# A change to a kernel

A Trainium2 kernel in raw Bass. Each change is traced through the code before it is run; then its result is given, and at the end why.

## The inputs

From the reference program:

~~~python
D_MODEL = 1024
BATCH = 1
SEQ = 256
DEPTH = 2
CHUNK = 64
D_MIX = 1024
GROUP_W = 256
HEAD_DIM = 64
A_Q_HEADS = 4
A_KV_HEADS = 2
A_WINDOW = 128
A_BACK = A_WINDOW // CHUNK - 1
POOL_WINDOWS = (2, 4, 8, 16)
POOL_CH = GROUP_W // len(POOL_WINDOWS)
C_HEADS = 4
C_BACK = 8
REL_CLIP = 128
RG_BLOCKS = 4
RG_BS = GROUP_W // RG_BLOCKS
CONV_W = 4
RG_C = 8.0
D_FF = 3584
N_EXPERTS = 8
TOP_K = 2
MOE_BLOCK = 256
N_DENSE = (DEPTH + 1) // 2
N_MOE = DEPTH // 2
EPS = 1e-6
NEG_INF = -1e30
IN_SPLITS = (A_Q_HEADS * HEAD_DIM, A_KV_HEADS * HEAD_DIM, A_KV_HEADS * HEAD_DIM,
             GROUP_W,
             C_HEADS * HEAD_DIM, C_HEADS * HEAD_DIM, C_HEADS * HEAD_DIM,
             GROUP_W, GROUP_W)
D_IN = 2048
kernel_name = 'hybrid_streaming_head_group_block'
_drawn_inputs = setup_inputs
def setup_inputs(seed: int = 0) -> dict:
    key = jax.random.key(seed)
    ks = jax.random.split(key, 32)
    f32 = jnp.float32
    nrm = lambda k, shape, sc: jax.random.normal(k, shape, f32) * sc
    u = jax.random.uniform(ks[16], (DEPTH, GROUP_W), f32, minval=0.9, maxval=0.999)
    sbase = u ** (1.0 / RG_C)
    rg_lambda = jnp.log(sbase) - jnp.log1p(-sbase)
    return {
        'x': nrm(ks[0], (BATCH, SEQ, D_MODEL), 1.0),
        'norm_mix_pre': 1.0 + nrm(ks[1], (DEPTH, D_MODEL), 0.05),
        'w_in': nrm(ks[2], (DEPTH, D_MODEL, D_IN), D_MODEL ** -0.5),
        'attn_sinks': nrm(ks[3], (DEPTH, A_Q_HEADS), 0.5),
        'pool_w': nrm(ks[4], (DEPTH, len(POOL_WINDOWS), POOL_CH, POOL_CH), POOL_CH ** -0.5),
        'pool_scale': 1.0 + nrm(ks[5], (DEPTH, GROUP_W), 0.1),
        'rel_bias': nrm(ks[6], (DEPTH, C_HEADS, 2 * REL_CLIP + 1), 0.1),
        'conv_w': nrm(ks[7], (DEPTH, CONV_W, GROUP_W), CONV_W ** -0.5),
        'conv_b': nrm(ks[8], (DEPTH, GROUP_W), 0.01),
        'rg_w_a': nrm(ks[9], (DEPTH, RG_BLOCKS, RG_BS, RG_BS), RG_BS ** -0.5),
        'rg_b_a': nrm(ks[10], (DEPTH, GROUP_W), 0.01),
        'rg_w_x': nrm(ks[11], (DEPTH, RG_BLOCKS, RG_BS, RG_BS), RG_BS ** -0.5),
        'rg_b_x': nrm(ks[12], (DEPTH, GROUP_W), 0.01),
        'rg_lambda': rg_lambda,
        'w_out': nrm(ks[13], (DEPTH, D_MIX, D_MODEL), D_MIX ** -0.5),
        'norm_mix_post': 1.0 + nrm(ks[14], (DEPTH, D_MODEL), 0.05),
        'norm_ffn_pre': 1.0 + nrm(ks[15], (DEPTH, D_MODEL), 0.05),
        'norm_ffn_post': 1.0 + nrm(ks[17], (DEPTH, D_MODEL), 0.05),
        'ffn_w_gate': nrm(ks[18], (N_DENSE, D_MODEL, D_FF), D_MODEL ** -0.5),
        'ffn_w_up': nrm(ks[19], (N_DENSE, D_MODEL, D_FF), D_MODEL ** -0.5),
        'ffn_w_down': nrm(ks[20], (N_DENSE, D_FF, D_MODEL), D_FF ** -0.5),
        'router_w': nrm(ks[21], (N_MOE, D_MODEL, N_EXPERTS), D_MODEL ** -0.5),
        'moe_w_gate': nrm(ks[22], (N_MOE, N_EXPERTS, D_MODEL, D_FF), D_MODEL ** -0.5),
        'moe_w_up': nrm(ks[23], (N_MOE, N_EXPERTS, D_MODEL, D_FF), D_MODEL ** -0.5),
        'moe_w_down': nrm(ks[24], (N_MOE, N_EXPERTS, D_FF, D_MODEL), D_FF ** -0.5),
    }
def setup_inputs(seed=0):
    import zlib
    import numpy as np
    out = dict(_drawn_inputs(seed))
    spreads = {}
    factors = {'attn_sinks': 8.0, 'rg_b_a': 2.991, 'rg_b_x': 8.0}
    for name, (base, spread) in spreads.items():
        noise = np.random.default_rng([zlib.crc32(name.encode()), seed]).standard_normal(out[name].shape)
        drawn = base * np.exp(spread * noise) if base else spread * noise
        out[name] = __import__('jax').numpy.asarray(drawn.astype(out[name].dtype))
    for name, factor in factors.items():
        out[name] = (out[name] * factor).astype(out[name].dtype)
    return out
~~~

## The kernel

This version passes the check below. Parts that the changes do not touch are left out, as marked.

~~~python
import concourse.bass as bass
from concourse import mybir
F32 = mybir.dt.float32
F32R = mybir.dt.float32r
BF16 = mybir.dt.bfloat16
I32 = mybir.dt.int32
ALU = mybir.AluOpType
ACT = mybir.ActivationFunctionType
AX = mybir.AxisListType
P = 128
S = 256
TT = S // P
D = 1024
KT = D // P
FF = 3584
FB = FF // 512
# ... lines 17 to 22 left out
UNIT = 2048
NRING = 7
NHI = 6
LEAD = 5
AHEAD = 3
MOE_UNITS = 6 * FB
# ... lines 29 to 47 left out
NSTATIC = len(STATIC)
LAYER_AT = [0, len(MIX_UNITS) + MOE_UNITS]
FFN0_AT = len(MIX_UNITS)
def loads(u, slot):
    return sum(1 for n in range(u + 1) if n % NRING == slot)
def moe_slot(m):
    order = [(NSTATIC + s) % NRING for s in range(3)] + list(range(NRING, 2 * NRING))
    order += [(NSTATIC + s) % NRING for s in range(3, NRING)]
    return order[m % (2 * NRING)]
def build(nc, A, out):
    base = -(-nc.sbuf_base // 64) * 64
    place = [base]
    def sb(name, shape, dt=F32, at=None):
        size = 2 if dt == BF16 else 4
        for n in shape[1:]:
            size *= n
        off = place[0] if at is None else at
        if at is None:
            place[0] += -(-size // 32) * 32
        return nc.alloc_sbuf_tensor_at(name, shape, dt, offset=off)
    ring_a = sb("ring_a", [P, NRING, UNIT])
    ring_a_lo = sb("ring_a_lo", [P, NRING, UNIT], F32R, at=base)
    mix_base = place[0]
    ring_b = sb("ring_b", [P, NRING, UNIT])
    ring_b_lo = sb("ring_b_lo", [P, NRING, UNIT], F32R, at=mix_base)
    mix_end = place[0]
    w_hi = sb("w_hi", [P, NHI, UNIT], F32R)
    x_at = place[0]
    x = sb("x", [P, TT, D])
# ... lines 77 to 81 left out
    xn = sb("xn", [P, TT, D])
    gpost_at = place[0]
    gpost = sb("gpost", [P, D])
    s_at = place[0]
    s_buf = sb("s_buf", [P, 512])
    t_buf = sb("t_buf", [P, 512])
# ... lines 88 to 94 stand in the diff
    taken_m = sb("taken_m", [P, TT, NE], BF16, at=s_at + 1536)
    gpre = sb("gpre", [P, D], at=gpre_at)
    vrows = sb("vrows", [V_ROWS, P], at=gpost_at)
    vec = sb("vec", [P, V_ROWS])
    ident = sb("ident", [P, P])
    iota_row = sb("iota_row", [P, P])
# ... lines 101 to 103 left out
    small = sb("small", [P, 64])
# ... lines 105 to 136 left out
    late_at = mix_end - 4 * UNIT
# ... lines 138 to 142 left out
    relrow = sb("relrow", [8, RELW], at=gpost_at + 1024)
    sil = sb("sil", [P, 4, S], at=ffn_at)
    hid = sb("hid", [P, 4, S], at=ffn_at + 4096)
    hid_hi = [sb(f"hid_hi{a}", [P, 4, S], F32R, at=ffn_at + 8192 + 4096 * a) for a in range(2)]
    hid_lo = [sb(f"hid_lo{a}", [P, 4, S], F32R, at=ffn_at + 16384 + 4096 * a) for a in range(2)]
    assert ffn_at + 24576 <= mix_end
    xg_hi, xg_lo = h_hi[:, 0:KT * P], h_lo[:, 0:KT * P]
# ... lines 150 to 163 stand in the diff
    slot_row = sb("slot_row", [P, 1], I32, at=gpre_at + 960)
    last_row = sb("last_row", [P, 4], I32, at=gpre_at + 992)
    iota_e = rt[:, 288:296]
    desc_e = rt[:, 296:304]
    decay_pos, decay_neg = rt[:, 304:308], rt[:, 308:312]
    eps_sum = rt[:, 312:313]
    ones_row = pick[0:1, 0, :]
    warm_cells = rt[:, 313:324]
# ... lines 172 to 177 stand in the diff
    rel_pad = nc.dram_tensor("rel_pad", (8, RELW), F32, kind="Internal").ap()
    def sem(name):
        return nc.alloc_semaphore(name)
    slot_in = [sem(f"slot_in{i}") for i in range(2 * NRING)]
# ... lines 182 to 196 left out
    acc_done = sem("acc_done")
# ... lines 198 to 258 left out
    post_root = sem("post_root")
    x_done = sem("x_done")
    weighed = sem("weighed")
# ... lines 262 to 265 left out
    hid_lo_done = sem("hid_lo_done")
# ... lines 267 to 276 left out
    y_evac = sem("y_evac")
    p_done = sem("p_done")
    pg_done = sem("pg_done")
    gather_ps = sem("gather_ps")
    xg_hi_done = sem("xg_hi_done")
    xg_lo_done = sem("xg_lo_done")
# ... lines 283 to 289 stand in the diff
        kind, a, b = unit
        if kind == "win":
            return A["w_in"][l, a]
        if kind == "wout":
# ... lines 294 to 296 left out
        return A[f"moe_w_{kind}"][bass.ds(e, 1), a, b].rearrange("o p c -> (o p) c")
    def load_unit(eng, s, l, unit, e=None):
        eng.dma_start(slot_ap(s), unit_src(l, unit, e)).then_inc(slot_in[s], 16)
    def ring_lo(s):
        return ring_a_lo[:, s, :] if s < NRING else ring_b_lo[:, s - NRING, :]
# ... lines 302 to 319 left out
    def _(sp):
        sp.dma_start(x[:, 0, :], A["x"][0, 0:P, :]).then_inc(x_in[0], 16)
        for n, (l, unit) in enumerate(STATIC):
            if n == 0:
                src = unit_src(l, unit)
                sp.dma_start(ring_a[:, 0, 0:UNIT // 2], src[:, 0:UNIT // 2]).then_inc(half_in, 16)
                sp.dma_start(ring_a[:, 0, UNIT // 2:UNIT], src[:, UNIT // 2:UNIT]).then_inc(slot_in[0], 16)
                continue
            if n >= NRING:
                sp.wait_ge(unit_used, n - NRING + 1)
            load_unit(sp, n % NRING, l, unit)
        def expert(i, e, first):
            for m, unit in enumerate(FFN_UNITS):
                s = moe_slot(m)
                if first and m < 2 * NRING:
                    if s < NRING:
                        last = max(n for n in range(NSTATIC) if n % NRING == s)
                        sp.wait_ge(unit_used, last + 1)
                    else:
                        sp.wait_ge(sc_ps["c"], 6)
                        sp.wait_ge(pv_ps["a"], 2)
                        sp.wait_ge(pool_ps, 2)
                        sp.wait_ge(yd_done, 2)
                        if s == 2 * NRING - 1:
                            sp.wait_ge(pv_ps["c"], 2)
                else:
                    sp.wait_ge(unit_used, NSTATIC + MOE_UNITS * i + m - 2 * NRING + 1)
                load_unit(sp, s, 1, unit, e)
                if m == Y_STORE_AT:
                    sp.wait_ge(y_evac, i + 1)
                    rows = slice(0, P) if first else bass.ds(i * P, P)
                    sp.dma_start(y_rows[rows, :], y_slots[:, :]).then_inc(y_wr, 16)
        expert(0, 0, True)
        with sp.Fori(1, NE) as i:
            expert(i, i, False)
        n_pass = load_passes(sp)
        with sp.If(n_pass > NE):
            with sp.Fori(NE, n_pass) as i:
                e = sp.value_load(ev[0:1, bass.ds(i - (NE - 1), 1)], **ev_range)
                expert(i, e, False)
        for q in range(4):
            t, c = q // 2, 512 * (q % 2)
            sp.wait_ge(x_done, 13 + q)
            sp.dma_start(out[0, t * P:t * P + P, c:c + 512], x[:, t, c:c + 512]).then_inc(out_done, 16)
        sp.wait_ge(out_done, 64)
    @block.gpsimd
    def _(gp):
        steps = [0]
        def step(ins):
            steps[0] += 1
            ins.then_inc(pool_step, 1)
            gp.wait_ge(pool_step, steps[0])
        def diag(t, value, mult, pattern):
            step(gp.memset(t[:, :], 0.0))
            step(gp.affine_select(out=t[:, :], in_=t[:, :], compare_op=ALU.not_equal, fill=1.0, base=value,
                                  pattern=pattern, channel_multiplier=mult))
        diag(ident, 0, 1, [[-1, P]])
# ... lines 377 to 398 left out
        gp.dma_start(small[:, 0:8], A["attn_sinks"].rearrange("l h -> (l h)").partition_broadcast(P)).then_inc(params_in, 16)
        for t, c, w in ((0, 0, 2), (0, 64, 4), (1, 0, 8), (1, 64, 16)):
            step(gp.memset(invw[c:c + 64, t, :], 1.0 / w))
        step(gp.iota(invw[:, :, 0:16], pattern=[[0, 2], [1, 16]], base=1, channel_multiplier=0,
# ... lines 403 to 420 left out
        step(gp.iota(iota_e, pattern=[[1, NE]], base=0, channel_multiplier=0, allow_small_or_imprecise_dtypes=True))
        step(gp.iota(desc_e, pattern=[[-1, NE]], base=NE, channel_multiplier=0, allow_small_or_imprecise_dtypes=True))
        gp.engine_nop().then_inc(consts, 1)
        gp.wait_ge(rel_out, 16)
        gp.dma_start(hankel[:, :, :], bass.AP(rel_pad.tensor, 1, [[1, P], [RELW, 8], [1, S]])).then_inc(hankel_in, 16)
        W = S + 16
        for l in range(2):
            if l == 1:
                gp.wait_ge(x_done, 8)
# ... lines 430 to 432 left out
            step(gp.tensor_tensor(win_a[:, :, 1:W], pin[:, :, 1:W], pin[:, :, 0:W - 1], ALU.add))
            step(gp.tensor_tensor(win_b[:, :, 2:W], win_a[:, :, 2:W], win_a[:, :, 0:W - 2], ALU.add))
            step(gp.tensor_copy(win_b[0:64, 0, :], win_a[0:64, 0, :]))
            step(gp.tensor_tensor(win_a[:, 1, 4:W], win_b[:, 1, 4:W], win_b[:, 1, 0:W - 4], ALU.add))
            step(gp.tensor_copy(win_b[0:64, 1, :], win_a[0:64, 1, :]))
            step(gp.tensor_tensor(win_b[64:P, 1, 8:W], win_a[64:P, 1, 8:W], win_a[64:P, 1, 0:W - 8], ALU.add))
# ... lines 439 to 441 left out
            gp.tensor_tensor(pd[:, :, :], pd[:, :, :], pin[:, :, 16:W], ALU.subtract).then_inc(pool_ready, 1)
# ... lines 443 to 445 left out
        gp.affine_select(out=tri[:, :], in_=tri[:, :], compare_op=ALU.is_gt, fill=0.0, base=0,
                         pattern=[[1, P]], channel_multiplier=-1).then_inc(consts, 1)
        gp.iota(token_id[:, :, :], pattern=[[P, TT], [0, 2]], base=0, channel_multiplier=1,
                allow_small_or_imprecise_dtypes=True).then_inc(token_ids, 1)
        n_pass = load_passes(gp)
        last_pass = load_last(gp)
        with gp.Fori(0, last_pass) as i:
            gp.wait_ge(idx_done, i + 1)
            gp.sem_inc(row_seen, 1)
            gp.indirect_dma_start(xg_rows[:, :], None, h_rows[:, :],
                                  bass.IndirectOffsetOnAxis(ap=slot_row[:, 0:1], axis=0)).then_inc(xg_in, 16)
        gp.wait_ge(y_wr, 16 * n_pass + Y_BASE)
        gp.wait_ge(unit_used, NSTATIC + MOE_UNITS * last_pass + MOE_UNITS - 2 * NRING + TT)
        gp.sem_inc(row_seen, 1)
        gp.wait_ge(last_idx, 1)
        for t in range(TT):
            for c in range(2):
# ... lines 463 to 468 stand in the diff
        def hi(u, slot=None, uses=None, buf=None):
            slot = u % NRING if slot is None else slot
            buf = u % NHI if buf is None else buf
            act.wait_ge(slot_in[slot], 16 * (loads(u, slot) if uses is None else uses))
            if not isinstance(u, int) or u >= NHI:
                act.wait_ge(unit_used, u - NHI + 1)
            nc.scalar.activation(w_hi[:, buf, :], slot_ap(slot), ACT.Copy).then_inc(hi_done, 1)
        def hi_half(b):
            c = slice(UNIT // 2 * b, UNIT // 2 * (b + 1))
# ... lines 478 to 481 left out
            nc.scalar.activation(w_hi[:, 0, c], ring_a[:, 0, c], ACT.Copy).then_inc(half_hi if b == 0 else hi_done, 1)
        def hi_moe(i, m):
            s = moe_slot(m)
            before = loads(NSTATIC - 1, s) if s < NRING else 0
            per = MOE_UNITS // (2 * NRING)
            hi(NSTATIC + MOE_UNITS * i + m, slot=s, uses=before + per * i + m // (2 * NRING) + 1,
               buf=(NSTATIC + m) % NHI)
# ... lines 489 to 496 left out
        def warm(func):
            warmed[0] += 1
            nc.scalar.activation(warm_cells[:, warmed[0] - 1:warmed[0]], eps_sum, func)
        def post_square(n, q, src, junk, ready):
            ready(q)
            if q > 1:
                act.wait_ge(post_ssq, 4 * n + q - 1)
            nc.scalar.activation(junk(q), src(q), ACT.Square, accum_out=small[:, 12 + q:13 + q]).then_inc(post_ssq, 1)
        def post_rooted(n, t):
            act.wait_ge(post_ms, 2 * n + t + 1)
            act.wait_ge(post_ssq, 4 * n + 2 * t + 2)
            nc.scalar.activation(small[:, 16 + t:17 + t], small[:, 13 + 2 * t:14 + 2 * t], ACT.Sqrt, scale=1.0 / D,
                                 bias=post_part[:, t:t + 1]).then_inc(post_root, 1)
        def pre_square(n, q):
            t = q // 2
            sl = slice(512 * (q % 2), 512 * (q % 2) + 512)
            if n == 0:
                act.wait_ge(x_in[t], 16)
            else:
                act.wait_ge(x_done, 4 * (n - 1) + q + 1)
            nc.scalar.activation(xn[:, t, sl], x[:, t, sl], ACT.Square, accum_out=small[:, 8 + q:9 + q]).then_inc(ssq, 1)
# ... lines 518 to 522 left out
        def h_evac(n, q):
            act.wait_ge(ht_ps, 4 * n + q + 1)
            nc.scalar.activation(h_part(h_hi, q), part(bank[4 + q]), ACT.Copy).then_inc(ht_hi, 1)
# ... lines 526 to 550 left out
        def k_evac(l):
            act.wait_ge(k_turn, l + 1)
            nc.scalar.activation(k_a[:, :], bank[4][:, 0:S], ACT.Copy).then_inc(k_out, 1)
        def exps(l, kind):
# ... lines 555 to 566 left out
            if kind == "a":
                act.wait_ge(sink_done, l + 1)
                nc.scalar.activation(small[:, 52:60], small[:, 52:60], ACT.Exp).then_inc(exp_done[kind], 1)
        def pt_evac(l, kind):
# ... lines 571 to 573 left out
            for b in range(3):
                act.wait_ge(pt_ps[kind], 3 * l + b + 1)
                nc.scalar.activation(probs_t[:, b, :], bk[b][:, :], ACT.Copy).then_inc(pt_out[kind], 1)
        def y_evac_hi(l, kind):
# ... lines 578 to 580 left out
            nc.scalar.activation(h_hi[:, k * S:(k + 2) * S], bank[2][:, :], ACT.Copy).then_inc(y_hi[kind], 1)
# ... lines 582 to 588 left out
        def next_post(n):
            if n:
                act.wait_ge(x_done, 4 * n)
            act.dma_start(gpost[:, :], posts[n].partition_broadcast(P)).then_inc(gpost_in, 16)
        def block_end(last, n, early, late):
            def ready(q):
                if q < 3:
                    act.wait_ge(y_ps, 3 * n + q + 1)
                else:
                    act.wait_ge(unit_used, last + 1)
# ... lines 599 to 636 left out
        for l in range(2):
# ... lines 638 to 641 left out
            for q in range(5):
# ... lines 643 to 646 left out
                if l == 0 and q == 2:
                    act.wait_ge(lam_abs, 1)
                    nc.scalar.activation(small[:, 60:64], small[:, 60:64], ACT.Exp, scale=-1.0).then_inc(lam_exp, 1)
# ... lines 650 to 677 left out
            nc.scalar.activation(th[:, :, :], th[:, :, :], ACT.Sqrt).then_inc(mult_done, 1)
# ... lines 679 to 696 left out
            for j in range(FB):
# ... lines 698 to 715 left out
                if j > 1:
                    act.wait_ge(unit_used, f0 + FFN_AT["down", j - 2, 1] + 1)
                nc.scalar.activation(hid_hi[j % 2][:, :, :], hid[:, :, :], ACT.Copy).then_inc(hid_hi_done, 1)
# ... lines 719 to 722 left out
        warm(ACT.Exp)
        def y_out(i):
            act.wait_ge(unit_used, NSTATIC + MOE_UNITS * i)
            act.wait_ge(y_wr, 16 * i + Y_BASE)
            for a in range(2):
                r = nc.scalar.activation(y_slots[:, 512 * a:512 * a + 512], bank[2 + a][:, :], ACT.Copy)
            r.then_inc(y_evac, 1)
        def xg_evac(i):
            for b in range(2):
                act.wait_ge(gather_ps, 2 * i + b + 1)
                nc.scalar.activation(xg_hi[:, 512 * b:512 * b + 512], bank[5 + b][:, :], ACT.Copy).then_inc(xg_hi_done, 1)
        def mh_evac(i, j):
            act.wait_ge(t_done, FB * i + j + 1)
            nc.scalar.activation(mh_hi[j % 2], bank[4][:, :], ACT.Copy).then_inc(hid_hi_done, 1)
        def one_pass(i, last):
            done = LEAD
            y_out(i)
            for j in range(FB):
# ... lines 741 to 744 left out
                act.wait_ge(unit_used, NSTATIC + MOE_UNITS * i + at + 1)
                act.wait_ge(h_done, FB * (i + 1) + j)
                nc.scalar.activation(sm_buf[:, :], bank[0][:, :], ACT.Silu).then_inc(silu_done, 1)
                if j > 0:
                    mh_evac(i, j - 1)
            for m in range(done, MOE_UNITS - 1):
                hi_moe(i, m)
            if not last:
                xg_evac(i + 1)
            hi_moe(i, MOE_UNITS - 1)
            if last:
                free = NSTATIC + MOE_UNITS * i + MOE_UNITS - 2 * NRING
                act.wait_ge(unit_used, free + 3)
                act.dma_start(glast[:, :], A["norm_ffn_post"][1].partition_broadcast(P)).then_inc(glast_in, 16)
            if last:
                mh_evac(i, FB - 1)
                for t in range(TT):
# ... lines 762 to 767 stand in the diff
                    hi_moe(i + 1, m)
        xg_evac(0)
        act.wait_ge(gate_arg, 1)
        nc.scalar.activation(gate_e, gate_e, ACT.Exp).then_inc(gate_exp, 1)
        warm(ACT.Silu)
        hi_moe(0, LEAD - 1)
        act.wait_ge(y_zero, 1)
        one_pass(0, False)
        n_pass = load_passes(act)
        last_pass = load_last(act)
# ... lines 778 to 789 stand in the diff
    def _(dve):
        steps = [0]
        def step(ins):
            steps[0] += 1
            ins.then_inc(dve_step, 1)
            dve.wait_ge(dve_step, steps[0])
        V = nc.vector
        next_lo = [0]
        def lo(u, slot=None, buf=None):
            slot = u % NRING if slot is None else slot
            buf = u % NHI if buf is None else buf
            dve.wait_ge(hi_done, u + 1)
            V.tensor_tensor(ring_lo(slot), slot_ap(slot), w_hi[:, buf, :], ALU.subtract).then_inc(lo_done, 1)
        def lo_half(b):
            c = slice(UNIT // 2 * b, UNIT // 2 * (b + 1))
            dve.wait_ge(half_hi if b == 0 else hi_done, 1)
            V.tensor_tensor(ring_a_lo[:, 0, c], ring_a[:, 0, c], w_hi[:, 0, c], ALU.subtract)\
                .then_inc(half_lo if b == 0 else lo_done, 1)
        def lo_moe(i, m):
            lo(NSTATIC + MOE_UNITS * i + m, slot=moe_slot(m), buf=(NSTATIC + m) % NHI)
# ... lines 810 to 816 left out
        t_bufs = (t_buf, s_buf)
        def h_low(n, q):
            dve.wait_ge(ht_hi, 4 * n + q + 1)
            V.tensor_tensor(h_part(h_lo, q), part(bank[4 + q]), h_part(h_hi, q), ALU.subtract).then_inc(ht_lo, 1)
        def block_norms(n, scale, pre, early=None, late=None):
            def mean_part(dst, src, sem_in, count, sem_out):
                dve.wait_ge(sem_in, count)
                V.tensor_scalar(dst, src, 1.0 / D, EPS, ALU.mult, ALU.add).then_inc(sem_out, 1)
            def post_mean(t):
                mean_part(post_part[:, t:t + 1], small[:, 12 + 2 * t:13 + 2 * t], post_ssq, 4 * n + 2 * t + 1, post_ms)
            def pre_mean(t):
                mean_part(pre_part[:, t:t + 1], small[:, 8 + 2 * t:9 + 2 * t], ssq, 4 * pre + 2 * t + 1, ms)
            def inverse(t, at, sem_in, count):
# ... lines 830 to 841 stand in the diff
                t, c = q // 2, slice(512 * (q % 2), 512 * (q % 2) + 512)
                dve.wait_ge(weighed, 4 * n + q + 1)
                V.scalar_tensor_tensor(x[:, t, c], buf(q)[:, :], small[:, 16 + t:17 + t], x[:, t, c], ALU.mult, ALU.add)\
                    .then_inc(x_done, 1)
            def apply(q):
                t, c = q // 2, slice(512 * (q % 2), 512 * (q % 2) + 512)
                g = bank[2 + q % 2][:, :] if n is None else gpre[:, c]
                V.scalar_tensor_tensor(xn[:, t, c], x[:, t, c], small[:, 18 + t:19 + t], g, ALU.mult, ALU.mult)\
                    .then_inc(xn_done, 1)
            def post(t):
                inverse(t, 16, post_root, 2 * n + t + 1)
                update(2 * t)
                update(2 * t + 1)
            def pre_scale(t):
# ... lines 856 to 858 left out
                if n is not None:
                    dve.wait_ge(x_done, 4 * n + 2 * t + 2)
# ... lines 861 to 875 left out
                apply(3)
                h_low(0, 2)
                h_low(0, 3)
                next_lo[0] = 1
# ... lines 880 to 888 stand in the diff
                post(1)
            else:
                post_mean(0)
                weigh(0)
                weigh(1)
                post(0)
# ... lines 895 to 902 left out
                post(1)
# ... lines 904 to 908 left out
        def nmaxes(l, kind):
            bk = [bank[5], bank[6], bank[7]] if kind == "a" else [bank[0], bank[1], bank[3]]
            o = 20 if kind == "a" else 36
            for done, b in enumerate((1, 2, 0)):
# ... lines 913 to 915 left out
                r = V.tensor_reduce(small[:, at:at + n], bk[b][:, :].rearrange("p (h k) -> p h k", h=n), AX.X, ALU.max,
# ... lines 917 to 921 left out
            sink = small[:, 4 * l:4 * l + 4]
            for t in range(TT):
                m = small[:, o + 4 * t:o + 4 * t + 4]
# ... lines 925 to 971 left out
        for l in range(2):
            u0 = LAYER_AT[l]
            if l == 0:
# ... lines 975 to 979 left out
                V.tensor_tensor(small[:, 60:64], lam, dy, ALU.max).then_inc(lam_abs, 1)
# ... lines 981 to 985 left out
                V.reciprocal(invw[:, :, 0:16], invw[:, :, 0:16]).then_inc(invw_done, 1)
# ... lines 987 to 1015 left out
            V.scalar_tensor_tensor(th[:, :, :], gr[:, :, :], 1.0, th[:, :, :], ALU.add, ALU.mult).then_inc(m2_done, 1)
# ... lines 1017 to 1027 left out
            for t in range(2):
                sl = slice((2 + t) * S, (3 + t) * S)
# ... lines 1030 to 1038 left out
            sl = slice(6 * S, 8 * S)
            gdf = gd[:, :, :].rearrange("p a s -> p (a s)")
            step(V.tensor_copy(h_hi[:, sl], gdf))
            V.tensor_tensor(h_lo[:, sl], gdf, h_hi[:, sl], ALU.subtract).then_inc(yd_done, 1)
# ... lines 1043 to 1052 left out
            for j in range(FB):
                at = FFN_AT["up", j, 1]
                if j == 1:
# ... lines 1056 to 1060 left out
                    r.then_inc(hid_lo_done, 1)
# ... lines 1062 to 1064 left out
                if j > 0:
                    dve.wait_ge(hid_lo_done, j)
# ... lines 1067 to 1075 left out
                V.tensor_tensor(hid_lo[j % 2][:, :, :], hid[:, :, :], hid_hi[j % 2][:, :, :], ALU.subtract).then_inc(hid_lo_done, 1)
# ... lines 1077 to 1087 left out
        stab = rt[:, 96:120].rearrange("p (t c) -> p t c", t=TT)
        gtab = rt[:, 120:144].rearrange("p (t c) -> p t c", t=TT)
# ... lines 1090 to 1103 left out
        for t in range(TT):
            other, own = (lg[:, t, :].unsqueeze(a).to_broadcast([P, NE, NE]) for a in (1, 2))
            V.tensor_tensor(match[:, t, :, 0:NE], other, own, ALU.is_gt)
            r = V.tensor_tensor(match[:, t, :, NE:2 * NE], other, own, ALU.is_equal)
# ... lines 1108 to 1111 left out
        step(V.tensor_reduce(sel, match[:, :, :, :], AX.X, ALU.add))
        V.tensor_scalar(taken_m[:, :, :], sel, 1.5, None, ALU.is_lt).then_inc(taken, 1)
        V.tensor_scalar(eq, sel, 1.5, NO_SLOT, ALU.is_gt, ALU.mult)
        V.tensor_scalar(oh1, sel, 0.0, None, ALU.is_equal)
        V.tensor_scalar(oh2, sel, 1.0, None, ALU.is_equal)
        V.memset(stab, NO_SLOT)
        step(V.memset(gtab, 0.0))
        dve.wait_ge(rank_ps, 1)
        step(V.tensor_tensor(stab[:, :, 0:NE], eq, bank[7][:, 0:TT * NE].rearrange("p (t e) -> p t e", t=TT), ALU.add))
        for t in range(TT):
            r = V.tensor_scalar(pick[:, t, :], iota_row[:, :], stab[:, t, 0:1], None, ALU.is_equal)
# ... lines 1123 to 1125 left out
        def picks(i):
            for t in range(TT):
                r = V.tensor_scalar(pick[:, t, :], iota_row[:, :], stab[:, t, bass.ds(i, 1)], None, ALU.is_equal)
            r.then_inc(p_done, 1)
        def xg_lows(i):
            for b in range(2):
# ... lines 1132 to 1142 stand in the diff
        def one_pass(i, last):
            done = LEAD
            for j in range(FB):
                at = FFN_AT["up", j, 1]
                for m in range(done, at + AHEAD):
# ... lines 1148 to 1151 left out
                dve.wait_ge(silu_done, FB * (i + 1) + j + 1)
                dve.wait_ge(unit_used, NSTATIC + MOE_UNITS * i + at + 1)
                if j > 0:
                    dve.wait_ge(t_done, FB * i + j)
                V.tensor_tensor(tm_buf[:, :], sm_buf[:, :], bank[1][:, :], ALU.mult).then_inc(h_done, 1)
# ... lines 1157 to 1171 stand in the diff
            lo_moe(i, MOE_UNITS - 2)
            if last:
                lo_moe(i, MOE_UNITS - 1)
                mh_low(i, FB - 1)
                for t in range(TT):
                    dve.wait_ge(acc_in[t], 32)
# ... lines 1178 to 1183 stand in the diff
                for m in range(LEAD):
                    lo_moe(i + 1, m)
        xg_lows(0)
        lo_moe(0, LEAD - 2)
# ... lines 1188 to 1191 left out
        step(V.scalar_tensor_tensor(lg, oh1, -3.0e38, lg, ALU.mult, ALU.add))
        step(V.tensor_reduce(m2, lg, AX.X, ALU.max))
        V.tensor_tensor(gate_e, m2, m1, ALU.subtract).then_inc(gate_arg, 1)
# ... lines 1195 to 1197 left out
        V.tensor_tensor_scan(order, cnt, over, 0.0, ALU.mult, ALU.add)
        dve.wait_ge(gate_exp, 1)
        step(V.tensor_scalar(den, gate_e, 1.0, None, ALU.add))
        step(V.reciprocal(den, den))
        for i in range(MAX_EXTRA):
            V.scalar_tensor_tensor(selx[:, i, :], order, float(i + 1), over, ALU.is_equal, ALU.mult)
# ... lines 1204 to 1206 left out
        V.tensor_scalar(lst[:, 4:5], order[:, NE - 1:NE], float(NE - 1), None, ALU.add)
        step(V.tensor_scalar(lst[:, 0:1], order[:, NE - 1:NE], float(NE), None, ALU.add))
# ... lines 1209 to 1212 left out
        V.tensor_tensor(gtab[:, :, 0:NE], g1, g2, ALU.add)
        step(V.tensor_reduce(lst[:, 1:1 + MAX_EXTRA], tmpx, AX.X, ALU.add))
# ... lines 1215 to 1217 left out
        step(V.tensor_reduce(tabs[:, :, NE:NE + MAX_EXTRA], tmp4, AX.X, ALU.add))
        V.tensor_scalar(stab[:, :, NE:NE + MAX_EXTRA], stab[:, :, NE:NE + MAX_EXTRA], -float(P), None, ALU.add)
        def of_choice(dst, src):
# ... lines 1221 to 1224 left out
            step(V.tensor_reduce(dst, prod, AX.X, ALU.add))
        rank, expert, more, big, at_row, keep = (r_idx[:, 32 + 4 * a:36 + 4 * a] for a in range(6))
        of_choice(rank, stab[:, :, 0:NE])
# ... lines 1228 to 1230 left out
        step(V.tensor_scalar(expert, expert, 1.0, None, ALU.add))
        step(V.scalar_tensor_tensor(more, more, float(NE - 1), expert, ALU.add, ALU.subtract))
        step(V.tensor_tensor(more, more, big, ALU.mult))
        step(V.tensor_tensor(at_row, expert, more, ALU.add))
        step(V.tensor_tensor(keep, at_row, big, ALU.add))
        step(V.tensor_scalar(keep, keep, lst[:, 4:5], 1.0, ALU.subtract, ALU.not_equal))
        step(V.scalar_tensor_tensor(rank, at_row, float(P), rank, ALU.mult, ALU.add))
        step(V.tensor_tensor(rank, rank, keep, ALU.mult))
        V.tensor_copy(last_row[:, :], rank).then_inc(last_idx, 1)
        lo_moe(0, LEAD - 1)
        one_pass(0, False)
        n_pass = load_passes(dve)
        last_pass = load_last(dve)
# ... lines 1244 to 1251 stand in the diff
    def _(pe):
        T = nc.tensor
        def split_mm(dst, l_hi, l_lo, r_hi, r_lo, first, last):
            T.matmul(dst, l_lo, r_hi, start=first, stop=False, skip_group_check=True)
            T.matmul(dst, l_hi, r_lo, start=False, stop=False, skip_group_check=True)
            return T.matmul(dst, l_hi, r_hi, start=False, stop=last, skip_group_check=True)
        pairs = [0]
        def ht(k, c, n):
            return slice(k * S + c, k * S + c + n)
        def keep_warm(n, b=3):
            for _ in range(n):
                T.matmul(bank[b][:, 0:P], ident[:, :], ident[:, :], start=True, stop=True)
        def logits(t, half):
            pe.wait_ge(ht_lo, 13 + 2 * t + half)
            for k in range(4 * half, 4 * half + 4):
                w = slice(k * NE, k * NE + NE)
                r = split_mm(bank[t][0:NE, 0:P], rw_hi[:, w], rw_lo[:, w], h_hi[:, ht(k, t * P, P)],
# ... lines 1269 to 1271 left out
        def logits_turn(t):
            pe.wait_ge(logit_out, t + 1)
            T.transpose(bank[2][:, t * NE:t * NE + NE], logits_t[:, t * P:t * P + P], ident[0:NE, 0:NE])\
                .then_inc(logit_t, 1)
        def turn_h(n, q):
            t, k0 = q // 2, 4 * (q % 2)
            pe.wait_ge(xn_done, 4 * n + q + 1)
            for k in range(4):
                r = T.transpose(bank[4 + q][:, k * P:k * P + P], xn[:, t, (k0 + k) * P:(k0 + k) * P + P], ident[:, :])
# ... lines 1281 to 1286 left out
        def w_in_rows(l, q, t):
            u = LAYER_AT[l] + q
            buf = u % NHI
            wh = w_hi[:, buf, :].rearrange("p (k c) -> p k c", c=256)
# ... lines 1291 to 1302 left out
        def w_in(l, q):
            u = LAYER_AT[l] + q
            buf = u % NHI
# ... lines 1306 to 1406 left out
        def w_out(l, n, t):
            u = LAYER_AT[l] + 8 + n
            k0 = 2 * WOUT_ORDER[n]
            buf = u % NHI
# ... lines 1411 to 1422 left out
        def ffn_columns(j, kind, b0):
            for b in range(2):
                u = FFN0_AT + FFN_AT[kind, j, b]
                buf = u % NHI
# ... lines 1427 to 1436 left out
        def ffn_rows(kind, b0, b, t):
            u = FFN0_AT + FFN_AT[kind, 0, b]
            buf = u % NHI
# ... lines 1440 to 1456 left out
        def ffn_down(j, b, t):
            u = FFN0_AT + FFN_AT["down", j, b]
            buf = u % NHI
            pe.wait_ge(hid_lo_done, j + 1)
            pe.wait_ge(lo_done, u + 1)
            for a in range(2):
                for f in range(2):
                    c = f * D + 512 * a
                    ff = 2 * b + f
# ... lines 1466 to 1483 left out
        for l in range(2):
            w_in_rows(l, 0, 0)
            if l == 0:
# ... lines 1487 to 1489 left out
                T.transpose(bank[2][:, 0:V_ROWS], vrows[:, :], ident[0:V_ROWS, 0:V_ROWS]).then_inc(vec_ps, 1)
# ... lines 1491 to 1573 left out
        T.matmul(bank[7][:, 0:NE], tri[:, :], m[:, 0, :], start=True, stop=True)
        T.matmul(bank[7][:, NE:2 * NE], ones[:, :], m[:, 0, :], start=True, stop=False)
        T.matmul(bank[7][:, NE:2 * NE], tri[:, :], m[:, 1, :], start=False, stop=True)
        T.matmul(bank[7][:, 2 * NE:3 * NE], ones[:, :], m[:, 0, :], start=True, stop=False)
        T.matmul(bank[7][:, 2 * NE:3 * NE], ones[:, :], m[:, 1, :], start=False, stop=True).then_inc(rank_ps, 1)
        def gather_first():
            for b in range(2):
                for a in range(4):
                    k = 4 * b + a
                    for t in range(TT):
                        r = T.matmul(bank[5 + b][:, a * P:a * P + P], xn[:, t, k * P:k * P + P], pick[:, t, :],
                                     start=(t == 0), stop=(t == TT - 1))
                r.then_inc(gather_ps, 1)
        def slot_tokens(i):
            pe.wait_ge(p_done, i + 2)
            for t in range(TT):
                r = T.matmul(bank[7][:, 0:2], pick[:, t, :], token_id[:, t, :], start=(t == 0), stop=(t == TT - 1))
            r.then_inc(idx_ps, 1)
        def gathered(i):
            pe.wait_ge(xg_in, 16 * i + 16)
            for b in range(2):
                for a in range(4):
                    k = 4 * b + a
# ... lines 1597 to 1609 stand in the diff
            return (NSTATIC + m) % NHI, ring_lo(moe_slot(m))
        def up_proj(i, j, kind, dst, free):
            for b in range(2):
                buf, w_lo = unit_wait(i, (kind, j, b))
                if b == 0:
                    pe.wait_ge(free, FB * (i + 1) + j)
                if j == 0:
                    pe.wait_ge(xg_lo_done, 2 * i + b + 1)
                for k in range(4):
                    kk = 4 * b + k
                    r = split_mm(dst[:, :], xg_hi[:, kk * P:kk * P + P], xg_lo[:, kk * P:kk * P + P],
                                 w_hi[:, buf, k * 512:k * 512 + 512], w_lo[:, k * 512:k * 512 + 512],
                                 kk == 0, kk == KT - 1)
                r.then_inc(unit_used, 1)
        def turn(i, j):
            pe.wait_ge(h_done, FB * (i + 1) + j + 1)
            pe.wait_ge(hid_lo_done, FB * (i + 1) + j)
# ... lines 1627 to 1632 stand in the diff
            if j == 0:
                pe.wait_ge(y_evac, i + 1)
            for b in halves:
                buf, w_lo = unit_wait(i, ("down", j, b))
                for f in range(2):
                    ff = 2 * b + f
                    for a in range(2):
                        c = f * D + 512 * a
                        r = split_mm(bank[2 + a][:, :], mh_hi[j % 2][:, ff * P:ff * P + P], mh_lo[j % 2][:, ff * P:ff * P + P],
                                     w_hi[:, buf, c:c + 512], w_lo[:, c:c + 512],
                                     j == 0 and ff == 0, j == FB - 1 and ff == 3)
                r.then_inc(unit_used, 1)
            return r
# ... lines 1646 to 1650 left out
        def one_pass(i, last):
            for j in range(FB):
                up_proj(i, j, "gate", bank[0], silu_done)
                if j > 0:
                    turn(i, j - 1)
                up_proj(i, j, "up", bank[1], h_done)
                if j == 1 and not last:
                    slot_tokens(i)
# ... lines 1659 to 1665 stand in the diff
            if not last:
                gathered(i)
# ... lines 1668 to 1674 stand in the diff
        with pe.Fori(1, last_pass) as i:
            one_pass(i, False)
        one_pass(last_pass, True)
        scatter(n_pass)
# ... lines 1679 to 1682 left out
def kernel(**inputs):
# ... lines 1684 to 1686 left out
    def win_units(w):
# ... lines 1688 to 1690 left out
        return u.reshape(2, 8, P, UNIT)
    def row_units(w):
        n = w.shape[0]
        return w.reshape(n, -1, 2, P, D).transpose(0, 1, 3, 2, 4).reshape(n, -1, P, UNIT)
    def wide_units(w):
        n = w.shape[0]
        return w.reshape(n, 2, 4, P, FB, 512).transpose(0, 4, 1, 3, 2, 5).reshape(n, FB, 2, P, UNIT)
    def down_units(w):
        n = w.shape[0]
        return row_units(w).reshape(n, FB, 2, P, UNIT)
    laid = {"w_in": win_units, "w_out": row_units}
    for name in ("gate", "up", "down"):
        units = down_units if name == "down" else wide_units
# ... lines 1704 to 1712 left out
    out = nc.dram_tensor("out_x", (1, S, D), F32, kind="ExternalOutput").ap()
    build(nc, args, out)
    return run_bass_kernel_spmd(nc, [arrays], core_ids=[0]).results[0]["out_x"]
~~~

## The check

Each version is built for the chip and then run in the instruction-level simulator with its race detector on. The run must end, and the outputs must be finite and agree with the reference within bounds. A version can fail by a data race, a semaphore race, a deadlock, NaN or inf, wrong values, a read of memory that it has not written, or a refusal by the build. The simulator fills memory that was never written with NaN and refuses most reads of bytes that still belong to an earlier tile.

## Change 1, to the kernel above

~~~diff
--- before.py
+++ after.py
@@ -88,7 +88,7 @@
     gpre_at = place[0]
     place[0] += 2048
     pickg = sb("pickg", [P, TT, P])
-    put = sb("put", [P, TT, P])
+    put = sb("put", [P, TT, P], F32R)
     pick = sb("pick", [P, TT, P], at=s_at)
     tri = sb("tri", [P, P], BF16, at=s_at + 1024)
     ones = sb("ones", [P, P], BF16, at=s_at + 1280)
@@ -150,14 +150,19 @@
     mh_hi, mh_lo = ([h[:, KT * P + 512 * a:KT * P + 512 * a + 512] for a in range(2)] for h in (h_hi, h_lo))
     acc = [[sb(f"acc{t}{c}", [P, D], at=base + moe_slot(MOE_UNITS - 2 * NRING + t) * UNIT * 4 + 4096 * c)
             for c in range(2)] for t in range(TT)]
+    acc_hi = [sb(f"acc_hi{t}", [P, D], F32R, at=base + moe_slot(MOE_UNITS - 2 * NRING + t) * UNIT * 4 + 4096) for t in range(TT)]
+    acc_lo = [sb(f"acc_lo{t}", [P, D], F32R, at=base + moe_slot(MOE_UNITS - 2 * NRING + t) * UNIT * 4) for t in range(TT)]
     glast = sb("glast", [P, D], at=base + moe_slot(MOE_UNITS - 2 * NRING + 2) * UNIT * 4)
     xg_rows = sb("xg_rows", [P, D], at=gpost_at)
     y_slots = sb("y_slots", [P, D], at=xn_at)
+    last_w0 = sb("last_w0", [P, 512], at=gpost_at)
+    last_w1 = sb("last_w1", [P, 512], at=gpost_at + 2048)
     sm_buf = sb("sm_buf", [P, 512], at=xn_at + 4096)
     tm_buf = sb("tm_buf", [P, 512], at=xn_at + 6144)
     r_tmp = sb("r_tmp", [P, 120], at=gpre_at)
     r_idx = sb("r_idx", [P, 96], at=gpre_at + 512)
     logits_t = sb("logits_t", [NE, S], at=s_at + 2048)
+    ident_r = sb("ident_r", [P, P], F32R, at=s_at + 2048)
     match = sb("match", [P, TT, NE, 2 * NE], at=s_at + 3072)
     before_e = sb("before_e", [P, NE, NE], at=gpost_at)
     token_id = sb("token_id", [P, TT, 2], at=gpre_at + 896)
@@ -172,6 +177,9 @@
     post_part, pre_part = rt[:, 232:234], rt[:, 234:236]
     gate_e = rt[:, 64:66]
     gate_w = rt[:, 66:70]
+    gate_slot = small[:, 20:21]
+    gate_col = small[:, 24:28].rearrange("p (t c) -> p t c", t=TT)
+    pair_ones = small[:, 28:30]
     bank = [nc.alloc_psum_tensor(f"bank{i}", [P, 512], F32) for i in range(8)]
     h_rows = nc.dram_tensor("h_rows", (S, D), F32, kind="Internal").ap()
     y_rows = nc.dram_tensor("y_rows", ((NE + MAX_EXTRA) * P, D), F32, kind="Internal").ap()
@@ -283,7 +291,12 @@
     put_ps = sem("put_ps")
     put_done = sem("put_done")
     scatter_ps = sem("scatter_ps")
-    f_done = sem("f_done")
+    y_last = sem("y_last")
+    y_last_hi = sem("y_last_hi")
+    y_last_lo = sem("y_last_lo")
+    acc_hi_done = sem("acc_hi_done")
+    acc_lo_done = sem("acc_lo_done")
+    last_inv = sem("last_inv")
     def slot_ap(s):
         return ring_a[:, s, :] if s < NRING else ring_b[:, s - NRING, :]
     def unit_src(l, unit, e=None):
@@ -463,6 +476,12 @@
                 k = 2 * c + t
                 gp.indirect_dma_start(acc[t][c][:, :], None, y_rows[:, :],
                                       bass.IndirectOffsetOnAxis(ap=last_row[:, k:k + 1], axis=0)).then_inc(acc_in[t], 16)
+        gp.wait_ge(last_inv, 1)
+        for q in range(2):
+            gp.wait_ge(weighed, 12 + q + 1)
+            buf, c = (tm_buf, sm_buf)[q], slice(512 * q, 512 * q + 512)
+            step(gp.tensor_scalar(buf[:, :], buf[:, :], small[:, 16:17], None, ALU.mult))
+            gp.tensor_tensor(x[:, 0, c], buf[:, :], x[:, 0, c], ALU.add).then_inc(x_done, 1)
     @block.scalar
     def _(act):
         next_hi = [0]
@@ -762,6 +781,10 @@
                     act.wait_ge(acc_in[t], 32)
                     nc.scalar.activation(acc[t][0][:, :], acc[t][0][:, :], ACT.Copy, scale=gate_w[:, t:t + 1])\
                         .then_inc(acc_scaled, 1)
+                for t in range(TT):
+                    act.wait_ge(acc_done, t + 1)
+                    nc.scalar.activation(acc_hi[t][:, :], acc[t][0][:, :], ACT.Copy).then_inc(acc_hi_done, 1)
+                warm(ACT.Sqrt)
             else:
                 mh_evac(i, FB - 1)
                 for m in range(LEAD):
@@ -778,12 +801,15 @@
         with act.Fori(1, last_pass) as i:
             one_pass(i, False)
         one_pass(last_pass, True)
-        y_out(n_pass)
-        warm(ACT.Sqrt)
+        for a in range(2):
+            act.wait_ge(y_last, a + 1)
+            act.wait_ge(put_done, 1)
+            nc.scalar.activation(xg_hi[:, 512 * a:512 * a + 512], bank[2 + a][:, :], ACT.Copy, scale=gate_slot)\
+                .then_inc(y_last_hi, 1)
         for q in range(4):
-            post_square(3, q, lambda q: acc[q // 2][0][:, 512 * (q % 2):512 * (q % 2) + 512],
-                        lambda q: xg_hi[:, 512 * (q % 2):512 * (q % 2) + 512],
-                        lambda q: act.wait_ge(f_done, q + 1))
+            post_square(3, q, lambda q: bank[[5, 6, 7, 4][q]][:, :],
+                        lambda q: y_slots[:, 512 * (q % 2):512 * (q % 2) + 512],
+                        lambda q: act.wait_ge(scatter_ps, q + 1))
             if q % 2:
                 post_rooted(3, q // 2)
     @block.vector
@@ -830,12 +856,12 @@
                 dve.wait_ge(sem_in, count)
                 step(V.reciprocal(small[:, at + t:at + t + 1], small[:, at + t:at + t + 1]))
             def buf(q):
-                return (t_bufs if n < 3 else (tm_buf, sm_buf))[q % 2]
+                return t_bufs[q % 2] if n < 3 else (tm_buf, sm_buf, last_w0, last_w1)[q]
             def weigh(q):
                 t, c = q // 2, slice(512 * (q % 2), 512 * (q % 2) + 512)
-                y = bank[4 + q][:, :] if n < 3 else acc[t][0][:, c]
+                y = bank[4 + q if n < 3 else [5, 6, 7, 4][q]][:, :]
                 dve.wait_ge(post_ssq, 4 * n + q + 1)
-                if q > 1:
+                if q > 1 and n < 3:
                     dve.wait_ge(x_done, 4 * n + q - 1)
                 V.tensor_tensor(buf(q)[:, :], y, scale(q), ALU.mult).then_inc(weighed, 1)
             def update(q):
@@ -880,9 +906,9 @@
             elif pre is None:
                 post_mean(0)
                 weigh(0)
-                add_scatter((3,))
                 weigh(1)
-                post(0)
+                dve.wait_ge(post_root, 2 * n + 1)
+                V.reciprocal(small[:, 16:17], small[:, 16:17]).then_inc(last_inv, 1)
                 post_mean(1)
                 weigh(2)
                 weigh(3)
@@ -1132,11 +1158,6 @@
                 dve.wait_ge(xg_hi_done, 2 * i + b + 1)
                 V.tensor_tensor(xg_lo[:, 512 * b:512 * b + 512], bank[5 + b][:, :], xg_hi[:, 512 * b:512 * b + 512],
                                 ALU.subtract).then_inc(xg_lo_done, 1)
-        def add_scatter(quarters):
-            for q in quarters:
-                dve.wait_ge(scatter_ps, q + 1)
-                sl = acc[q // 2][0][:, 512 * (q % 2):512 * (q % 2) + 512]
-                V.tensor_tensor(sl, sl, bank[[5, 6, 7, 4][q]][:, :], ALU.add).then_inc(f_done, 1)
         def mh_low(i, j):
             dve.wait_ge(hid_hi_done, FB * (i + 1) + j + 1)
             V.tensor_tensor(mh_lo[j % 2], bank[4][:, :], mh_hi[j % 2], ALU.subtract).then_inc(hid_lo_done, 1)
@@ -1157,15 +1178,18 @@
                 if j == 0 and not last:
                     picks(i + 1)
                 if j == 0 and last:
+                    step(V.memset(pair_ones, 1.0))
+                    V.tensor_copy(ident_r[:, :], ident[:, :])
                     for t in range(TT):
-                        r = V.tensor_scalar(pickg[:, t, :], iota_row[:, :], stab[:, t, bass.ds(i, 1)],
-                                            gtab[:, t, bass.ds(i, 1)], ALU.is_equal, ALU.mult)
+                        V.tensor_scalar(pickg[:, t, :], iota_row[:, :], stab[:, t, bass.ds(i, 1)], None, ALU.is_equal)
+                        r = V.tensor_scalar(gate_col[:, t, :], pair_ones, gtab[:, t, bass.ds(i, 1)], None, ALU.mult)
                     r.then_inc(pg_done, 1)
                 if j == 2 and not last:
                     dve.wait_ge(idx_ps, i + 1)
                     V.tensor_copy(slot_row[:, 0:1], bank[7][:, 0:1]).then_inc(idx_done, 1)
                 if j == 4 and last:
                     dve.wait_ge(put_ps, 1)
+                    V.tensor_copy(gate_slot, bank[7][:, TT * P:TT * P + 1])
                     V.tensor_copy(put[:, :, :].rearrange("p t s -> p (t s)"), bank[7][:, 0:TT * P]).then_inc(put_done, 1)
             if not last:
                 xg_lows(i + 1)
@@ -1178,6 +1202,9 @@
                     dve.wait_ge(acc_scaled, t + 1)
                     V.scalar_tensor_tensor(acc[t][0][:, :], acc[t][1][:, :], gate_w[:, 2 + t:3 + t], acc[t][0][:, :],
                                            ALU.mult, ALU.add).then_inc(acc_done, 1)
+                for t in range(TT):
+                    dve.wait_ge(acc_hi_done, t + 1)
+                    V.tensor_tensor(acc_lo[t][:, :], acc[t][0][:, :], acc_hi[t][:, :], ALU.subtract).then_inc(acc_lo_done, 1)
             else:
                 mh_low(i, FB - 1)
                 lo_moe(i, MOE_UNITS - 1)
@@ -1244,8 +1271,10 @@
         with dve.Fori(1, last_pass) as i:
             one_pass(i, False)
         one_pass(last_pass, True)
-        dve.wait_ge(acc_done, TT)
-        add_scatter((0, 1, 2))
+        for a in range(2):
+            dve.wait_ge(y_last_hi, a + 1)
+            V.scalar_tensor_tensor(xg_lo[:, 512 * a:512 * a + 512], bank[2 + a][:, :], gate_slot,
+                                   xg_hi[:, 512 * a:512 * a + 512], ALU.mult, ALU.subtract).then_inc(y_last_lo, 1)
         dve.wait_ge(glast_in, 16)
         block_norms(3, lambda q: glast[:, 512 * (q % 2):512 * (q % 2) + 512], None)
     @block.tensor
@@ -1597,13 +1626,23 @@
                     r = T.transpose(bank[5 + b][:, a * P:a * P + P], xg_rows[:, k * P:k * P + P], ident[:, :])
                 r.then_inc(gather_ps, 1)
         def scatter(n):
-            pe.wait_ge(y_evac, n + 1)
             pe.wait_ge(put_done, 1)
-            for q in range(4):
-                if q == 3:
-                    pe.wait_ge(hid_lo_done, FB * (n + 1))
-                T.matmul(bank[[5, 6, 7, 4][q]][:, :], put[:, q // 2, :], y_slots[:, 512 * (q % 2):512 * (q % 2) + 512],
-                         start=True, stop=True).then_inc(scatter_ps, 1)
+            for t in range(TT):
+                pe.wait_ge(acc_lo_done, t + 1)
+                for a in range(2):
+                    q = 2 * t + a
+                    if q == 3:
+                        pe.wait_ge(hid_lo_done, FB * (n + 1))
+                    b, c = bank[[5, 6, 7, 4][q]], slice(512 * a, 512 * a + 512)
+                    T.matmul(b[:, :], ident_r[:, :], acc_hi[t][:, c], start=True, stop=False)
+                    T.matmul(b[:, :], ident_r[:, :], acc_lo[t][:, c], start=False, stop=False)
+                for a in range(2):
+                    q = 2 * t + a
+                    b, c = bank[[5, 6, 7, 4][q]], slice(512 * a, 512 * a + 512)
+                    pe.wait_ge(y_last_hi, a + 1)
+                    T.matmul(b[:, :], put[:, t, :], xg_hi[:, c], start=False, stop=False)
+                    pe.wait_ge(y_last_lo, a + 1)
+                    T.matmul(b[:, :], put[:, t, :], xg_lo[:, c], start=False, stop=True).then_inc(scatter_ps, 1)
         def unit_wait(i, unit):
             m = FFN_AT[unit]
             pe.wait_ge(lo_done, NSTATIC + MOE_UNITS * i + m + 1)
@@ -1627,6 +1666,15 @@
             for f in range(4):
                 r = T.transpose(bank[4][:, f * P:f * P + P], tm_buf[:, f * P:f * P + P], ident[:, :])
             r.then_inc(t_done, 1)
+        def down_last(i):
+            j = FB - 1
+            buf, w_lo = unit_wait(i, ("down", j, 1))
+            for a in range(2):
+                for f in range(2):
+                    c, ff = f * D + 512 * a, 2 + f
+                    r = split_mm(bank[2 + a][:, :], mh_hi[j % 2][:, ff * P:ff * P + P], mh_lo[j % 2][:, ff * P:ff * P + P],
+                                 w_hi[:, buf, c:c + 512], w_lo[:, c:c + 512], False, f == 1)
+                r.then_inc(y_last, 1)
         def down_proj(i, j, halves):
             if 0 in halves:
                 pe.wait_ge(hid_lo_done, FB * (i + 1) + j + 1)
@@ -1659,7 +1707,10 @@
                 if j == 3 and last:
                     pe.wait_ge(pg_done, 1)
                     for t in range(TT):
-                        r = T.transpose(bank[7][:, t * P:t * P + P], pickg[:, t, :], ident[:, :])
+                        T.transpose(bank[7][:, t * P:t * P + P], pickg[:, t, :], ident[:, :])
+                    for t in range(TT):
+                        r = T.matmul(bank[7][:, TT * P:TT * P + 2], pickg[:, t, :], gate_col[:, t, :],
+                                     start=(t == 0), stop=(t == TT - 1))
                     r.then_inc(put_ps, 1)
                 if 0 < j < FB - 1:
                     down_proj(i, j - 1, (0, 1))
@@ -1668,7 +1719,11 @@
             down_proj(i, FB - 2, (0,))
             turn(i, FB - 1)
             down_proj(i, FB - 2, (1,))
-            down_proj(i, FB - 1, (0, 1))
+            if last:
+                down_proj(i, FB - 1, (0,))
+                down_last(i)
+            else:
+                down_proj(i, FB - 1, (0, 1))
         one_pass(0, False)
         n_pass = load_passes(pe)
         last_pass = load_last(pe)
~~~

### Trace

1. Hunks in order.
 - `put` becomes F32R.
 - `acc_hi[t]` lies over `acc[t][1]` and `acc_lo[t]` over `acc[t][0]`. `last_w0/1` lie at `gpost_at`, `ident_r` at `s_at + 2048`.
 - `gate_slot`, `gate_col`, `pair_ones` take `small` columns 20, 24-27, 28-29.
 - `f_done` goes; `y_last`, `y_last_hi`, `y_last_lo`, `acc_hi_done`, `acc_lo_done`, `last_inv` come.
 - GpSimd gains the last update of `x[:, 0, c]`, with two `x_done` increments.
 - ScalarE gains the `acc_hi` copies and scaled `xg_hi` copies, loses `y_out(n_pass)`, and squares PSUM banks 5, 6, 7, 4.
 - VectorE `weigh` gets four buffers for n = 3 and skips its `x_done` wait; `post(0)` becomes a reciprocal; `add_scatter` goes.
 - VectorE gains the gate columns, `gate_slot`, `acc_lo` and `xg_lo`.
 - TensorE `scatter` accumulates five operands' worth of sums in banks; `down_last` replaces the last half unit; a two-column matmul goes into bank 7.

2. Does overlaying `acc` lose data? ScalarE waits `acc_done, t + 1`, after VectorE's read of `acc[t][1]`, then writes `acc_hi[t]` there. VectorE waits `acc_hi_done, t + 1` before writing `acc_lo[t]` over `acc[t][0]`, an elementwise in-place subtract. Both waits close it.

3. Bank 7 in the last pass: two transposes fill columns 0-255, then a matmul with `start=(t == 0)` writes columns 256-257. By the Trainium skill's PSUM page a starting matmul clears written bits over the bank, not the data, so columns 0-255 survive. The second accumulates at t = 1. All 128 partitions get `sum pickg * gate`. VectorE evacuates column 256 and then 0-255, with `put_done` on the second; VectorE is FIFO, so `gate_slot` is covered. Scatter writes bank 7 (q = 2) only after `pe.wait_ge(put_done, 1)`.

4. Are `ident_r` bytes free? 512 bytes from `s_at + 2048` end at 2560; `match` begins at 3072, and `logits_t` was consumed before routing. `t_buf` serves only n < 3. Its copy precedes the `pg_done` instruction on VectorE, and TensorE waits `pg_done`. `pair_ones` is written under `step`. Other users of these `small` columns in left-out lines are not visible; the attention columns shown belong to earlier stages.

5. `down_last`: `unit_used` loses its last increment. Readers afterwards: GpSimd needs only 42 - 14 + 2 = 30 units into the last pass, ScalarE 31, SP at most 28 for m = 41, VectorE 38 for j = 6. The removed `y_out(n_pass)` was the only printed wait for all 42. Accumulation into banks 2 and 3 continues with `start=False` after the first half, and `y_last` marks a = 0, then a = 1. ScalarE reads bank 2 while TensorE may write bank 3: different banks. No hang here.

6. Removed `y_out(n_pass)` also held a `y_wr` wait; `y_slots` is now scratch for the squares while SP's last store may read it. The squares wait `scatter_ps`, which follows `acc_lo_done`, which follows `acc_in`, whose gathers follow `gp.wait_ge(y_wr, 16 * n_pass + Y_BASE)`. Ordered.

7. Overwriting `xg_hi` and `xg_lo`: the last `up_proj` is earlier in TensorE's program than `y_last`, and matmuls complete in order. `mh_hi` starts at `KT * P`, outside the 1024 columns. Bank 4 (q = 3) waits `hid_lo_done, FB * (n_pass + 1)`, equal to 7 from the dense layer plus 7 per pass. Cyclic waits were checked: ScalarE's acc work needs no `y_last`, VectorE's `xg_lo` needs `y_last_hi`, TensorE needs both in that order. No cycle.

8. Values: out[token] = acc + sum over slots of `put` times `gate_slot * y`, with hi and lo parts. An unmatched slot has gate 0. Squares and `weigh` read the full sums in banks 5, 6, 7, 4 after `scatter_ps, q + 1` and `post_ssq` in turn. Numerically sound.

9. `last_w0/1` cover `xg_rows`, whose transposes for the last pass are far behind. The four separate buffers justify dropping the reuse wait in `weigh`: q = 2, 3 no longer overwrite `tm_buf`, `sm_buf`, which GpSimd reads. As a buffer matter this is closed.

10. What else did that wait order? `x_done` stands at 12 before this stage. SP waits `x_done, 13 + q` and stores quarter q. GpSimd now increments for q = 0, 1; VectorE's `post(1)` calls `update(2)`, `update(3)`, which increment the same semaphore. Does `update(2)` wait for GpSimd? Its only wait is `weighed, 4 * n + q + 1` = 15, fulfilled by VectorE itself. Before it, `inverse(1, 16, post_root, 8)` waits ScalarE's root, which needs `post_ssq` and `post_ms`. The chain runs TensorE, ScalarE, VectorE; none of it waits for `x_done` 13 or 14.

11. Trip through: GpSimd waits `last_inv` and `weighed` 13, then runs two instructions per quarter, one under `step`. VectorE meanwhile does `post_mean(1)`, `weigh(2)`, `weigh(3)`, a reciprocal and `update(2)`. Either may raise 12 to 13. If `update(2)` does, SP's first wait passes and `x[:, 0, 0:512]` is stored while GpSimd may still be adding. Even in the usual order, the waits for 13, 14 and 15 can be met by increments of two engines with no order between them. In the earlier version all four came from VectorE alone. No other line separates them: `weighed` 13 and 14 are raised by VectorE before it goes on, which orders GpSimd after VectorE, not the reverse.

12. Remaining: GpSimd touches only SBUF operands; `small[:, 16:17]` is guarded by `last_inv`; writes to `x[:, 0]` and `x[:, 1]` are disjoint. The F32R matmuls pair F32R with F32R.

13. Weighing: the overlays and PSUM sums hold. The single fault found is structural on every schedule: one semaphore counted upward by two unordered engines under intermediate waits. The unordered store of `x` is its consequence, possible only on some timings, so the semaphore race is the likely first report, with a data race on `x` as the lesser alternative.

Verdict before the run: it fails with a semaphore race (chance of passing: 6 in 100).

### Result

The version failed with a semaphore race.

~~~text
SemaphoreRace: SP (I-893) waits for semaphore $203 x_done >= 13, which can be met by Pool (I-1116) (incremented it to 13) and also by DVE (I-3996) (incremented it to 14), DVE (I-3998) (incremented it to 15): on hardware the wait may pass after either.
~~~

## Trying a fix

Steps 10 and 11 found this: SP's `x_done >= 13` is met by Pool (I-1116) or by DVE (I-3996) and (I-3998), from `update(2)` and `update(3)`. GpSimd's quarters need their own count; making VectorE wait for GpSimd would tie together the two halves the change separates.

~~~diff
--- before.py
+++ after.py
@@ -298,4 +298,5 @@
     acc_lo_done = sem("acc_lo_done")
     last_inv = sem("last_inv")
+    x_pool = sem("x_pool")
     def slot_ap(s):
         return ring_a[:, s, :] if s < NRING else ring_b[:, s - NRING, :]
@@ -373,5 +374,8 @@
         for q in range(4):
             t, c = q // 2, 512 * (q % 2)
-            sp.wait_ge(x_done, 13 + q)
+            if q < 2:
+                sp.wait_ge(x_pool, q + 1)
+            else:
+                sp.wait_ge(x_done, 11 + q)
             sp.dma_start(out[0, t * P:t * P + P, c:c + 512], x[:, t, c:c + 512]).then_inc(out_done, 16)
         sp.wait_ge(out_done, 64)
@@ -482,5 +486,5 @@
             buf, c = (tm_buf, sm_buf)[q], slice(512 * q, 512 * q + 512)
             step(gp.tensor_scalar(buf[:, :], buf[:, :], small[:, 16:17], None, ALU.mult))
-            gp.tensor_tensor(x[:, 0, c], buf[:, :], x[:, 0, c], ALU.add).then_inc(x_done, 1)
+            gp.tensor_tensor(x[:, 0, c], buf[:, :], x[:, 0, c], ALU.add).then_inc(x_pool, 1)
     @block.scalar
     def _(act):
~~~

GpSimd alone raises `x_pool` to 1 and 2, and VectorE alone raises `x_done` from 12 to 13 and 14, so each of SP's four waits names one update. The new risks are a left-out wait for `x_done` above 14 and one more semaphore against the limit; both look small. A fault in the overlays or in the sums, hidden by this report, is the larger doubt, though the printed waits order them. Chance of passing: 85 in 100.

The patched version passed the check.

The pass confirms that `x_pool` and `x_done`, each raised by one engine in this stage, satisfy the check; the patched version was not run on a chip. It cures the fault and gives up no overlap: VectorE still does not wait for GpSimd. It costs one more semaphore. The forecast's possible wait above 14 in a left-out line was a guess, and the run ended without hanging on one. The printed lines show no other place to mend.

## Why change 1 failed

A wait for at least a count can race on an increment that it did not count, unless that increment is ordered after the wait or after the increments that it counted. This rule is settled from the tools' source. Before the change all four increments of this stage came from VectorE in program order, so every later one followed those already counted.

A chip could be harmed too. In the order the message shows, the second count lets the store of quarter 1 start before GpSimd's second add. The code has no other wait between them; the stale store itself was not run.

The trace in hindsight. The forecast was right. Step 10 decided it by finding no wait on GpSimd before `update(2)`, and step 11 followed the count.

Step 1 has two slips. "five operands' worth of sums": each quarter takes four matmuls, with `acc_hi`, `acc_lo`, `xg_hi` and `xg_lo`. "replaces the last half unit": `down_last` handles one whole unit, `("down", j, 1)`, half of the j block. Neither touched the finding.

The counts 30 and 28 in step 5, 15 and root 8 in step 10, and 12 before the stage recount correctly. Step 5's 31 is not all that ScalarE needs: it is the wait before the load of `glast`, while `hi_moe(i, MOE_UNITS - 1)` waits through `act.wait_ge(unit_used, u - NHI + 1)` for 41 - 6 + 1 = 36 units of the last pass. The wait before its Silu asks for `at + 1`; the lines that set `at` and `FFN_AT` for it are left out, but if it names the same `("up", j, 1)` unit as in VectorE's code, TensorE uses that unit before `down_last`. The 36 are still below the 41 that are counted there, so this slip did not touch the finding either.

Step 4 left the `small` columns resting on left-out lines. The patched version keeps the overlays, the bank 7 layout and those columns, so its run settles them for the check.

To carry over. When part of a sequence of updates moves to another engine, check every semaphore it increments: if a waiter uses intermediate counts, give each engine its own semaphore, or order each increment that a wait did not count after that wait or after the increments that it counted.
